# A change to a kernel

A Trainium2 kernel in raw Bass. Each change is traced through the code before it is run; then its result is given, and at the end why.

## The inputs

From the reference program:

~~~python
D_MODEL = 1024
BATCH = 1
SEQ = 512
DEPTH = 2
D_CONV = D_MODEL
CONV_WIDTH = 3
RET_HEADS = 4
RET_QK_DIM = 128
RET_V_DIM = 256
RET_QK = RET_HEADS * RET_QK_DIM
RET_V = RET_HEADS * RET_V_DIM
CHUNK = 128
ROPE_BASE = 10000.0
D_FF = 4 * D_MODEL
EPS = 1e-6
MAX_START = 1024
IN_SIZES = (D_CONV, D_CONV, D_CONV, RET_QK, RET_QK, RET_V, RET_V, D_MODEL, D_MODEL)
D_IN = 3 * D_CONV + 2 * RET_QK + 2 * RET_V + 2 * D_MODEL
DEPTH_2 = 1
GRID_W = 64
CTX_LEN = 256
N_MIXERS = 2
N_MOD = 6
NORM_EPS = 1e-6
NA_HEADS = 16
NA_HEAD_DIM = D_MODEL // NA_HEADS
NA_WIN_H = 8
NA_WIN_W = 16
HY_FILTER_WIDTH = 64
HY_EMB_DIM = 33
HY_BANDS = (HY_EMB_DIM - 1) // 2
HY_SHORT_WIDTH = 3
HY_DECAY_TARGET = 1e-2
HY_SHORT_DECAY_PCT = 0.3
HY_LONG_DECAY_PCT = 1.5
D_FF_2 = 2816
FFN_CONV_WIDTH = 3
_drawn_inputs = setup_inputs
def setup_inputs(seed=0):
    out = dict(first_inputs(seed))
    for name, value in second_inputs(seed + 1).items():
        if name != "x":
            out[name + "_2"] = value
    return out
def setup_inputs(seed=0):
    import zlib
    import numpy as np
    out = dict(_drawn_inputs(seed))
    spreads = {}
    factors = {'ret_norm': 6.576,
     'norm_final': 2.727,
     'l0_norm1_2': 7.842,
     'l0_na_q_gain_2': 8.0,
     'l0_na_k_gain_2': 8.0,
     'l0_na_rpb_2': 8.0,
     'l0_ffn_conv_b_2': 31.567,
     'l0_norm2_2': 8.0}
    for name, (base, spread) in spreads.items():
        noise = np.random.default_rng([zlib.crc32(name.encode()), seed]).standard_normal(out[name].shape)
        drawn = base * np.exp(spread * noise) if base else spread * noise
        out[name] = __import__('jax').numpy.asarray(drawn.astype(out[name].dtype))
    for name, factor in factors.items():
        out[name] = (out[name] * factor).astype(out[name].dtype)
    return out
~~~

## The kernel

This version passes the check below. Parts that the changes do not touch are left out, as marked.

~~~python
from contextlib import ExitStack
import numpy as np
import concourse.bass as bass
from concourse import mybir
F32 = mybir.dt.float32
F32R = mybir.dt.float32r
I32 = mybir.dt.int32
ACT = mybir.ActivationFunctionType
ALU = mybir.AluOpType
AX_X = mybir.AxisListType.X
P = 128
D = 1024
DT = D // P
S = 512
DEPTH = 2
EPS = 1e-6
RING = 4
BLK = DT * P
RH, RQK, RV = 4, 128, 256
# ... lines 20 to 22 left out
FF_GROUPS = FF // D
V_WIDE = 512
V_TILES = D // V_WIDE
QK_JOBS = 2 * RH
V_JOBS = RH * RV // P
G_JOBS = RH * RV // P
PAIR_JOBS = 2 * DT
CONV_JOBS = 3 * DT
O_JOBS = DT
JOB_V = 0
JOB_QK = JOB_V + V_JOBS
JOB_G = JOB_QK + QK_JOBS
JOB_RET = JOB_G + G_JOBS
JOB_CONV = JOB_RET + PAIR_JOBS
JOB_MIX = JOB_CONV + CONV_JOBS
JOB_O = JOB_MIX + PAIR_JOBS
JOB_FF = JOB_O + O_JOBS
FF_GROUP_JOBS = 2 * DT
LAYER_JOBS = JOB_FF + FF_GROUPS * FF_GROUP_JOBS
# ... lines 42 to 44 left out
TILE_OG = TILE_QK + QK_JOBS
# ... lines 46 to 53 left out
EV_MIX = EV_CONV + DT
EV_FF = EV_MIX + DT
EV_LAYER = EV_FF + FF_GROUPS * DT
# ... lines 57 to 65 left out
GRID_W, GRID_H = 64, S // 64
NH, HD = 16, 64
WIN = 16
CT = CTX // P
TILES = NH // 2
# ... lines 71 to 79 left out
HEAD_KEYS = S + CTX
# ... lines 81 to 95 left out
ATT_JOB = DEPTH * LAYER_JOBS
ATT_ROUND = ATT_JOB // RING
ATT_JOBS = 3 * TILES
WO_JOB = ATT_JOB + ATT_JOBS
WO_ROUND = WO_JOB // RING
WO_AHEAD = 4
FF2_ROUND = WO_ROUND + DT // RING
ATT_TILE = DEPTH * LAYER_TILES
ATT_EV = DEPTH * EV_LAYER
SH1, SC1, G1, SH2, SC2, G2 = range(6)
PAR_NORM1 = 0
PAR_NORM2 = PAR_NORM1 + DT
# ... lines 108 to 114 left out
PAR_KG = PAR_QG + 1
# ... lines 116 to 129 left out
def build(nc, x, ctx_in, weights, mod_weights, params, positions, decay, key_mask, rpb, block_ones, ident, out):
    ROUNDS = weights.shape[0] // RING
# ... lines 132 to 134 left out
    with ctx:
        sem = lambda name: ctx.enter_context(nc.semaphore(name))
        KB = 1024
# ... lines 138 to 148 left out
        w_raw = at("w_raw", 144 * KB, [RING, BLK])
        w_hi = at("w_hi", 160 * KB, [RING, BLK], F32R)
        w_lo = at("w_lo", 176 * KB, [RING, BLK], F32R)
# ... lines 152 to 207 left out
        w_hi_ready = sem("w_hi_ready")
        w_lo_ready = sem("w_lo_ready")
# ... lines 210 to 213 left out
        ss_ready = sem("ss_ready")
# ... lines 215 to 283 left out
        def job_of(T, kind):
            return ATT_JOB + 3 * T + ("k", "q", "v").index(kind)
# ... lines 286 to 292 left out
        def _(sp):
# ... lines 294 to 296 left out
            for q in range(RING):
                sp.dma_start(w_raw[:, q, :], weights[q]).then_inc(w_loaded[q], 16)
            def load_rounds(first, last):
                with sp.Fori(first, last) as i:
                    for q in range(RING):
                        sp.wait_ge(w_lo_ready, i * RING + (q - RING + 1))
                        sp.dma_start(w_raw[:, q, :], weights[i * RING + q]).then_inc(w_loaded[q], 16)
            load_rounds(1, ATT_ROUND)
            sp.wait_ge(jobs_done, ATT_JOB - FF_GROUP_JOBS + RING)
            sp.dma_start(ctx_sb[:, :, :], ctx_in).then_inc(ctx_loaded, 16)
            def load(n):
                sp.wait_ge(w_lo_ready, n - RING + 1)
                sp.dma_start(w_raw[:, n % RING, :], weights[n]).then_inc(w_loaded[n % RING], 16)
            def load_reach(head):
                if head + 2 < NH:
                    sp.wait_ge(bias_ready, head + 1)
                    sp.dma_start(toeplitz[:, head % 2, :], rpb[head + 2]).then_inc(toep_loaded[head % 2], 16)
            for n in range(ATT_JOB, ATT_JOB + 2 * RING - 1):
                load(n)
            for T in range(TILES):
                n = ATT_JOB + 3 * T + 2 * RING - 1
                load(n)
                load_reach(2 * T)
                load(n + 1)
                load_reach(2 * T + 1)
                load(n + 2)
            load(WO_JOB + 2 * RING - 1)
            load_rounds(WO_ROUND + 2, ROUNDS)
            for m in range(DT):
                sp.wait_ge(bank_free, ROUNDS * RING - DT + RING + m + 1)
                sp.dma_start(out[:, m, :], X[:, m, :]).then_inc(out_stored, 16)
# ... lines 328 to 342 stand in the diff
                pool.wait_ge(toep_loaded[head % 2], (head // 2 + 1) * 16)
                if head >= BIAS_SLOTS:
                    T, a = divmod(head - BIAS_SLOTS, 2)
                    pool.wait_ge(min_ready, 2 * STEPS * T + 2 * (STEPS - 1) + a + 1)
                for kind in range(3):
                    n = REAL_KEYS[kind]
                    o = (head % BIAS_SLOTS) * BIAS_LEN + kind * KEYS + REAL[kind].start
                    t = TOEPLITZ_OFF[kind]
                    last = nc.gpsimd.tensor_tensor(
# ... lines 352 to 369 stand in the diff
                for a, (l, r) in enumerate(((0, 0), (0, 1), (1, 0))):
                    mm = nc.tensor.matmul(dst, w[l], xs[r], start=start and a == 0, stop=stop and a == 2)
                return mm
            def job(n, q, hi, lo, tiles, kt=DT):
                pe.wait_ge(w_lo_ready, n + 1)
                pe.wait_ge(bank_free, n + 1)
                for k in range(kt):
                    if tiles is not None:
                        pe.wait_ge(tiles_ready, tiles + (k + 1))
                    mm = product(ps[:, q, :], (w_hi[:, q, k * P:(k + 1) * P], w_lo[:, q, k * P:(k + 1) * P]),
                                 (hi[:, k, :], lo[:, k, :]), k == 0, k == kt - 1)
                mm.then_inc(jobs_done, 1)
            def jobs(n0, count, hi, lo, tiles, kt=DT, before=None):
                with pe.Fori(0, count // RING) as i:
                    for q in range(RING):
                        if before is not None and q == 0:
                            pe.wait_ge(*before)
                        job(n0 + i * RING + q, q, hi, lo, tiles, kt)
            def norm_sum(v):
                pe.wait_ge(ss_ready, v + 1)
                nc.tensor.matmul(ps[:, NORM_BANK, :], ones[:, :], E[:, SUMSQ, :], start=True,
                                 stop=True).then_inc(ms_ready, 1)
            def value_jobs(n0, tiles):
                pe.wait_ge(bank_free, n0 + RING)
                for i in range(V_JOBS // RING):
                    for q in range(RING):
                        pe.wait_ge(w_lo_ready, n0 + i * RING + (q + 1))
                        for kk in range(V_TILES):
                            k = q * V_TILES + kk
                            pe.wait_ge(tiles_ready, tiles + (k + 1))
                            for t in range(TOK):
                                mm = product(ps[:, i * TOK + t, :],
                                             (H_hi[:, k, t * P:(t + 1) * P], H_lo[:, k, t * P:(t + 1) * P]),
                                             [w[:, q, kk * V_WIDE:(kk + 1) * V_WIDE] for w in (w_hi, w_lo)],
# ... lines 404 to 445 left out
            for L in range(DEPTH):
                n = L * LAYER_JOBS
                tiles = L * LAYER_TILES
                norm_sum(2 * L)
                value_jobs(n + JOB_V, tiles + TILE_H)
                jobs(n + JOB_QK, QK_JOBS, H_hi, H_lo, tiles + TILE_H)
                attention(L)
                jobs(n + JOB_G, G_JOBS, H_hi, H_lo, tiles + TILE_H, before=(dev_ready, L * RH + RH))
                with pe.Fori(0, PAIR_JOBS // RING) as i:
                    for q in range(RING):
                        if q % 2 == 0:
                            job(n + JOB_RET + i * RING + q, q, H_hi, H_lo, tiles + TILE_H)
                        else:
                            job(n + JOB_RET + i * RING + q, q, C_hi, C_lo, tiles + TILE_OG)
                jobs(n + JOB_CONV, CONV_JOBS, H_hi, H_lo, tiles + TILE_H)
                with pe.Fori(0, PAIR_JOBS // RING) as i:
                    for q in range(RING):
                        if q % 2 == 0:
                            job(n + JOB_MIX + i * RING + q, q, H_hi, H_lo, tiles + TILE_H)
                        else:
                            job(n + JOB_MIX + i * RING + q, q, B_hi, B_lo, tiles + TILE_BZ)
                jobs(n + JOB_O, O_JOBS, A_hi, A_lo, tiles + TILE_MIX)
                norm_sum(2 * L + 1)
                with pe.Fori(0, FF_GROUPS // 2) as g2:
                    for half, (hi, lo) in enumerate(((A_hi, A_lo), (C_hi, C_lo))):
                        g = g2 * 2 + half
                        ng = n + JOB_FF + g2 * (2 * FF_GROUP_JOBS) + half * FF_GROUP_JOBS
                        jobs(ng, DT, H_hi, H_lo, tiles + TILE_H2)
                        jobs(ng + DT, DT, hi, lo, tiles + TILE_FF + g2 * (2 * DT) + half * DT)
# ... lines 475 to 488 left out
            def weight_tiles(n, k):
                q = n % RING
                return w_hi[:, q, k * P:(k + 1) * P], w_lo[:, q, k * P:(k + 1) * P]
            def dense(T, kind, first, last):
                n = job_of(T, kind)
                if first == 0:
                    pe.wait_ge(w_lo_ready, n + 1)
# ... lines 496 to 501 left out
                for k in range(first, last):
# ... lines 503 to 506 left out
                if last == DT:
                    mm.then_inc(jobs_done, 1)
            def dense_ctx(T, kind):
                n = job_of(T, kind)
                pe.wait_ge(w_lo_ready, n + 1)
# ... lines 512 to 548 left out
            def scores(g):
# ... lines 550 to 556 left out
                first = (T % 2) * HEAD_KEYS + KEY0[i]
                for a, (l, r) in enumerate(((0, 0), (0, 1), (1, 0))):
                    for head in range(2):
                        rows = slice(HD * head, HD * head + HD)
                        mm = nc.tensor.matmul(
                            ps[:, SCORE_BANKS[head], :], (q_hi, q_lo)[l][rows, T % 2, i * P:(i + 1) * P],
                            (k_hi, k_lo)[r][rows, first:first + 2 * step].rearrange("p (a n) -> p a n", n=step)[:, :, 0:KEYS],
# ... lines 564 to 592 left out
            def output(m, first, last):
                if first == 0:
                    pe.wait_ge(w_lo_ready, WO_JOB + m + 1)
                    if m == 0:
                        pe.wait_ge(sq_ready["q"], TILES)
                    else:
                        pe.wait_ge(vt_ready, 2 * TILES)
                    if m == 3:
                        pe.wait_ge(v_ready, 2 * TILES)
                for k in range(first, last):
                    pe.wait_ge(o_split, k + 1)
                    mm = product(ps[:, m, :], weight_tiles(WO_JOB + m, k), (A_hi[:, k, :], A_lo[:, k, :]),
                                 k == 0, k == DT - 1)
                if last == DT:
# ... lines 607 to 626 left out
            for t in range(TILES):
                T, after = t + 1, t + 2
                for p in range(STEPS):
                    g = STEPS * t + p
                    turn(g, 0)
                    if T < TILES:
# ... lines 633 to 636 left out
                    if after < TILES:
# ... lines 638 to 641 left out
                    if t == TILES - 2 and p == 2:
                        output(0, 0, 2)
                    if t == TILES - 2 and p == 3:
                        output(0, 5, 6)
                        output(1, 0, 1)
                    if t == TILES - 1 and p == 0:
                        output(1, 4, 6)
                    if t == TILES - 1 and p == 1:
                        output(2, 3, 5)
                    if t == TILES - 1 and p >= 2:
                        output(3, 2 * p - 2, 2 * p)
                    turn(g, 1)
                    if g + 1 < TILES * STEPS:
# ... lines 655 to 657 left out
                    if T < TILES:
# ... lines 659 to 667 left out
                    if after < TILES:
# ... lines 669 to 679 left out
                    if t == TILES - 2 and p == 2:
                        output(0, 2, 5)
                        turn_values(T, 1)
                    if t == TILES - 2 and p == 3:
                        output(1, 1, 4)
                    if t == TILES - 1 and p == 0:
                        output(2, 0, 3)
                    if t == TILES - 1 and p == 1:
# ... lines 688 to 693 left out
            jobs(WO_JOB + WO_AHEAD, DT - WO_AHEAD, A_hi, A_lo, None)
            norm_sum(2 * DEPTH + 2)
            n, tile = FF2_ROUND * RING, ATT_TILE + 2 * DT
            for g, kt in enumerate(FF2_GROUPS):
                hi, lo = ((A_hi, A_lo), (B_hi, B_lo))[g % 2]
                jobs(n, 2 * kt, H_hi, H_lo, ATT_TILE + DT)
                jobs(n + 2 * kt, DT, hi, lo, tile, kt)
                n += 2 * kt + DT
                tile += kt
        @block.scalar
        def _(act):
            act.dma_start(par[:, :], params).then_inc(par_loaded, 16)
            act.dma_start(z_pos[:, :], positions).then_inc(par_loaded, 16)
            def ahead(r, q):
                s = (q + RING - 1) % RING
                m = r if q == 0 else r + 1
                if isinstance(m, int) and m >= ROUNDS:
# ... lines 711 to 713 left out
                nc.scalar.activation(w_hi[:, s, :], w_raw[:, s, :], ACT.Copy).then_inc(w_hi_ready, 1)
            def ahead_at(n):
                ahead(n // RING if n % RING == RING - 1 else n // RING - 1, (n + 1) % RING)
            def phase(r0, rounds, epilogue=None, per_body=1):
                with act.Fori(0, rounds // per_body) as i:
# ... lines 719 to 735 left out
            def first_high(q):
                act.wait_ge(w_loaded[q], 16)
                nc.scalar.activation(w_hi[:, q, :], w_raw[:, q, :], ACT.Copy).then_inc(w_hi_ready, 1)
# ... lines 739 to 757 left out
            for L in range(DEPTH):
                r = L * (LAYER_JOBS // RING)
                high_parts(2 * L)
                phase(r + JOB_V // RING, 1)
# ... lines 762 to 765 left out
                phase(r + JOB_V // RING + 1, (V_JOBS + QK_JOBS) // RING - 1)
# ... lines 767 to 775 left out
                phase(r + JOB_G // RING, G_JOBS // RING,
                      lambda r, i, s: evacuate(r, s, ACT.Sigmoid, Bf[:, s, :]))
                phase(r + JOB_RET // RING, PAIR_JOBS // RING, gates(Bf))
# ... lines 779 to 781 left out
                phase(r + JOB_CONV // RING, CONV_JOBS // RING, conv_in, per_body=3)
                phase(r + JOB_MIX // RING, PAIR_JOBS // RING, gates(Cf))
                phase(r + JOB_O // RING, O_JOBS // RING)
                root(2 * L + 1)
                high_parts(2 * L + 1)
                with act.Fori(0, FF_GROUPS) as g:
                    rg = r + JOB_FF // RING + g * (FF_GROUP_JOBS // RING)
                    act.wait_ge(mod_used, L * FF_GROUPS + g + 1)
                    act.dma_start(mod_w[:, :, :], mod_weights[L * FF_GROUPS + g]).then_inc(mod_loaded, 16)
                    phase(rg, DT // RING, lambda r, i, s: evacuate(r, s, ACT.Relu, E[:, s, :]))
                    phase(rg + DT // RING, DT // RING)
# ... lines 793 to 795 left out
            act.wait_ge(jobs_done, ATT_JOB + RING)
# ... lines 797 to 815 left out
            def projected(T, kind):
                if kind == "kc":
                    return ps[:, CTX_BANK, 0:CTX], k_lo_f[:, (T % 2) * HEAD_KEYS + S:(T % 2 + 1) * HEAD_KEYS]
                if kind == "k":
                    return ps[:, job_of(T, kind) % 2, :], k_lo_f[:, (T % 2) * HEAD_KEYS:(T % 2) * HEAD_KEYS + S]
                return ps[:, job_of(T, kind) % 2, :], q_lo_f[:, T % 2, :]
            def squares(T, kind):
# ... lines 823 to 825 left out
                else:
                    act.wait_ge(jobs_done, job_of(T, kind) + RING + 1)
# ... lines 828 to 852 left out
            ahead_at(ATT_JOB + 3)
# ... lines 854 to 860 left out
            ahead_at(ATT_JOB + 4)
            ahead_at(ATT_JOB + 5)
# ... lines 863 to 870 left out
            for t in range(TILES):
                T, after = t + 1, t + 2
                for p in range(STEPS):
                    g = STEPS * t + p
                    copy_turned(g, 0)
                    if p == 3 and after < TILES:
# ... lines 877 to 879 left out
                    if p == 1 and T < TILES:
                        if t == 0:
                            act.wait_ge(ctx_mm, 2)
                        ahead_at(job_of(after, "k"))
                    if g + 1 < TILES * STEPS:
                        for head in range(2):
                            exponential(g + 1, head)
                        if p == 0 and T < TILES:
# ... lines 888 to 890 left out
                    if p == 0 and T < TILES:
                        head_roots(T, "q")
                    if p == 3 and after < TILES:
                        head_roots(after, "kc")
                        head_roots(after, "k")
                    if T < TILES and p == 1:
                        ahead_at(job_of(after, "k") + 1)
                    if T < TILES and p == 2:
                        ahead_at(job_of(after, "k") + 2)
                    if t == TILES - 2 and p == 3:
                        ahead_at(WO_JOB + 3)
            for n in range(WO_JOB + RING, WO_JOB + DT + RING - 1):
# ... lines 903 to 905 left out
            r, m0 = FF2_ROUND, 0
            for g, kt in enumerate(FF2_GROUPS):
                def gate(r, i, s):
# ... lines 909 to 913 left out
                    m = i * 2 + (m0 + t)
# ... lines 915 to 917 left out
                phase(r, 2 * kt // RING, gate)
                if g < len(FF2_GROUPS) - 1:
                    phase(r + 2 * kt // RING, DT // RING)
                else:
                    for k in range(DT):
                        ahead(ROUNDS - DT // RING + k // RING, k % RING)
                r += (2 * kt + DT) // RING
                m0 += kt
        @block.vector
        def _(dve):
            fence = dve.drain
            V = nc.vector
            def split(whole, hi, lo, ready=tiles_ready):
                fence()
# ... lines 932 to 937 stand in the diff
                dve.wait_ge(jobs_done, r * RING + (q + 1 + RING))
            def sum_squares(m, first):
                fence()
                V.tensor_tensor(E[:, 0, :], X[:, m, :], X[:, m, :], ALU.mult)
                fence()
# ... lines 943 to 956 stand in the diff
                scaled(0)
# ... lines 958 to 964 stand in the diff
                add = V.tensor_tensor(X[:, m, :], X[:, m, :], ps[:, q, :], ALU.add)
                add.then_inc(bank_free, 1)
                if squares:
                    return sum_squares(m, first)
            V.memset(ones[:, :], 1.0)
            V.memset(eps[:, :], EPS)
            def add_square(m):
                fence()
                if m == 0:
                    return V.tensor_copy(E[:, SUMSQ, :], Hf[:, 0, :])
                return V.tensor_tensor(E[:, SUMSQ, :], E[:, SUMSQ, :], Hf[:, m, :], ALU.add)
            def rope_angles():
                dve.wait_ge(par_loaded, 32)
                V.tensor_copy(Cf[:, 0, :], z_pos[:, :])
# ... lines 979 to 995 left out
                                           op0=ALU.mult, op1=ALU.add)
                    fence()
                    if which == 0:
                        V.tensor_scalar(Cf[:, 2, :], Cf[:, 2, :], HALF_PI, None, ALU.add)
                        fence()
                    V.tensor_scalar(Cf[:, 4 + which, :], Cf[:, 2, :], PI_LOW, -PI_LOW, ALU.min, ALU.max)
                fence()
                V.tensor_scalar(Cf[P // 2:P, 5, :], Cf[P // 2:P, 5, :], -1.0, None, ALU.mult).then_inc(angles_ready, 1)
            pair_sum = lambda dst, a, b: V.tensor_tensor(Hf[:, dst:dst + 2, :], Hf[:, a:a + 2, :], Hf[:, b:b + 2, :], ALU.add)
            dve.wait_ge(x_squared, 2)
            pair_sum(0, 0, 2)
            dve.wait_ge(x_squared, X_PARTS)
            pair_sum(4, 4, 6)
            fence()
# ... lines 1010 to 1025 stand in the diff
                        fence()
                        V.tensor_scalar(small[:, 2:4], small[:, 0:2], -1.0 / RV, None, ALU.mult)
                        fence()
                        for h in range(2):
                            last = V.tensor_scalar(Cf[:, 0, h * RV:(h + 1) * RV], bank[:, h, :],
                                                   small[:, 2 + h:3 + h], None, ALU.add)
                        if i == 0:
# ... lines 1033 to 1042 stand in the diff
                        V.tensor_tensor(Cf[:, 0, :], ps[:, q, :], rope[:, 0, :], ALU.mult)
                        V.tensor_tensor(Cf[half:P, 1, :], ps[0:half, q, :], rope[0:half, 1, :], ALU.mult)
                        V.tensor_tensor(Cf[0:half, 1, :], ps[half:P, q, :], rope[half:P, 1, :],
                                        ALU.mult).then_inc(bank_free, 1)
                        fence()
# ... lines 1048 to 1053 stand in the diff
                    dve.wait_ge(sc_ready, L * (RH * TOK) + (u + 1))
                    if u >= 3:
                        dve.wait_ge(pv_done, L * (RH * TOK) + (u - 2))
                    V.tensor_tensor(st_tmp[:, u % 2, 0:n], ps[:, RET_BANKS[u % 3], 0:n], decay_sb[:, h, 0:n], ALU.mult)
                    split(st_tmp[:, u % 2, 0:n], ST[:, u % 3, 0, 0:n], ST[:, u % 3, 1, 0:n], st_ready)
                for i in range(G_JOBS // RING):
                    for q in range(RING):
                        m = i * RING + q
                        if m % 2 == 0:
                            dve.wait_ge(dev_ready, L * RH + (m // 2 + 1))
                            V.reciprocal(Af[:, m // 2, :], Af[:, m // 2, :])
                        fence()
                        dve.wait_ge(ev_ready, L * EV_LAYER + (EV_G + m + 1))
                        V.tensor_tensor(Bf[:, 4, :], Bf[:, q, :], ps[:, q, :], ALU.mult).then_inc(bank_free, 1)
                        V.scalar_tensor_tensor(out=Bf[:, 5, :], in0=Clf[:, m, :], scalar=column(PAR_RET + m, L),
                                               in1=Af[:, m // 2, :], op0=ALU.mult, op1=ALU.mult)
# ... lines 1070 to 1081 stand in the diff
                        s = 3 * t
                        rs = lambda s: r + JOB_CONV // RING + i * 3 + s // RING
                        m = i * RING + t
                        dve.wait_ge(ev_ready, L * EV_LAYER + i * RING + (EV_CONV + t + 1))
                        job_done(rs(s + 1), (s + 1) % RING)
                        V.tensor_tensor(z[:, t % 2, 2:S + 2], Cf[:, s % RING, :], ps[:, (s + 1) % RING, :],
                                        ALU.mult).then_inc(bank_free, 2)
                        fence()
                        V.tensor_scalar(Cf[:, 4, :], z[:, t % 2, 2:S + 2], column(PAR_CONV + 2 * DT, L, m), None, ALU.mult)
                        fence()
                        V.scalar_tensor_tensor(out=Cf[:, 5, :], in0=z[:, t % 2, 1:S + 1],
                                               scalar=column(PAR_CONV + DT, L, m), in1=Cf[:, 4, :],
                                               op0=ALU.mult, op1=ALU.add)
                        fence()
                        V.scalar_tensor_tensor(out=Cf[:, 4, :], in0=z[:, t % 2, 0:S],
# ... lines 1097 to 1106 stand in the diff
                        dve.wait_ge(ev_ready, L * EV_LAYER + i * 2 + (EV_MIX + q // 2 + 1))
                        job_done(r + JOB_MIX // RING + i, q + 1)
                        V.tensor_tensor(Cf[:, 4, :], Cf[:, q, :], ps[:, q + 1, :], ALU.mult).then_inc(bank_free, 2)
# ... lines 1110 to 1127 stand in the diff
                    for who, tiles, acc in ((1, MOD_CTX, ctx_acc[:, :, :]), (0, MOD_GROUP, mod_w[:, :, 0:P])):
                        if k == 0:
                            step = V.tensor_scalar(acc, mod_w[:, 0:tiles, 0:P], cond[:, 0, who:who + 1], None, ALU.mult)
                            fence()
                        else:
                            step = V.scalar_tensor_tensor(out=acc, in0=mod_w[:, 0:tiles, k * P:(k + 1) * P],
# ... lines 1134 to 1155 stand in the diff
                                par[:, bass.ds(lanes + PAR_BMOD, 2 * MOD_LAYER)], ALU.add)
                lanes = L * (2 * DT)
                V.tensor_tensor(mod_ctx[:, bass.ds(lanes, 2 * DT)], ps[:, MOD_BANK, 2 * MOD_LAYER:2 * MOD_LAYER + 2 * DT],
                                par[:, bass.ds(lanes + PAR_BCTX, 2 * DT)], ALU.add)
            def by_column(ap):
                return ap.rearrange("p (r c) -> p c r", c=GRID_W)
            def in_columns(ap):
                return ap.rearrange("p (c r) -> p c r", r=GRID_H)
            for a, (which, who, gain) in enumerate(((SC1, 0, PAR_N1), (SC1, 1, PAR_N1), (SC2, 0, PAR_N2))):
                fence()
                tiles = MOD_CTX if which < 2 else MOD_REST
                V.scalar_tensor_tensor(out=gains[:, a * DT:(a + 1) * DT].rearrange("p (g s) -> p g s", s=tiles),
                                       in0=all_of(which, who), scalar=1.0,
                                       in1=par[:, gain:gain + DT].rearrange("p (g s) -> p g s", s=tiles),
                                       op0=ALU.add, op1=ALU.mult)
# ... lines 1171 to 1174 left out
            for m in range(DT + 1):
# ... lines 1176 to 1179 left out
                if m:
                    dve.wait_ge(xn_squared, m)
                    last = add_square(m - 1)
            last.then_inc(ss_ready, 1)
            dve.wait_ge(ctx_squared, 1)
            V.tensor_reduce(ctx_sum[:, :], ctx_sq[:, :, :].rearrange("p k t -> p t k"), AX_X,
                            ALU.add).then_inc(ctx_ss_ready, 1)
            def adaptive(v, gain0, shift, columns_order):
                dve.wait_ge(rt_ready, v + 1)
                V.reciprocal(E[:, ROOT, :], E[:, ROOT, :])
                fence()
                def scaled(m):
                    src, rstd, dst = X[:, m, :], E[:, ROOT, :], Hlf[:, m, :]
                    if columns_order:
# ... lines 1194 to 1200 stand in the diff
                                           op1=ALU.subtract).then_inc(tiles_ready, 1)
                scaled(0)
# ... lines 1203 to 1209 stand in the diff
            fence()
            for m in range(DT + 1):
                if m < DT:
                    V.scalar_tensor_tensor(out=HC_lo_f[:, m, :], in0=ctx_sb[:, m, :],
                                           scalar=gains[:, DT + m:DT + m + 1], in1=ctx_root[:, :],
                                           op0=ALU.mult, op1=ALU.mult).then_inc(hc_scaled, 1)
                if m:
                    dve.wait_ge(hc_high, m)
                    V.scalar_tensor_tensor(out=HC_lo[:, m - 1, :], in0=HC_lo_f[:, m - 1, :],
                                           scalar=vector(SH1, m - 1, 1), in1=HC_hi[:, m - 1, :].bitcast(F32),
                                           op0=ALU.add, op1=ALU.subtract).then_inc(hc_ready, 1)
            V.memset(bias[:, BIAS_SLOTS * BIAS_LEN:], 0.0)
            for slot in range(BIAS_SLOTS):
                V.memset(bias[:, slot * BIAS_LEN + REAL[0].stop:slot * BIAS_LEN + KEYS], MASKED)
# ... lines 1224 to 1226 left out
            def item_parts(T, kind):
                if kind == "q":
                    return [x[:, T % 2, :] for x in (q_lo_f, q_hi, q_lo)]
                first = (T % 2) * HEAD_KEYS + (S if kind == "kc" else 0)
                return [x[:, first:first + (CTX if kind == "kc" else S)] for x in (k_lo_f, k_hi, k_lo)]
            def item_scaled(T, kind):
                root, gain = {"kc": (sq_kc, par[:, PAR_KG:PAR_KG + 1]), "k": (sq_k, par[:, PAR_KG:PAR_KG + 1]),
# ... lines 1234 to 1239 left out
                V.scalar_tensor_tensor(out=whole, in0=whole, scalar=gain, in1=root[:, :], op0=ALU.mult, op1=ALU.mult)
            def item_split(T, kind):
                whole, hi, lo = item_parts(T, kind)
                split(whole, hi, lo, item_ready[kind])
# ... lines 1244 to 1258 left out
            def values_out(T):
                n = job_of(T, "v")
                dve.wait_ge(jobs_done, n + RING + 1)
                V.tensor_copy(vt[:, :], ps[:, n % 2, :]).then_inc(vt_ready, 1)
                dve.wait_ge(ctx_mm, 2 * T + 2)
                V.tensor_copy(vt_ctx[:, :], ps[:, CTX_BANK, CTX:2 * CTX]).then_inc(vt_ready, 1)
            def values_turned(T, part):
                first, count = 4 * part, 4 - part
                dve.wait_ge(v_mm, 2 * T + part + 1)
                V.tensor_copy(v_sb[:, T % 2, first:first + count, :].rearrange("p a v -> p (a v)"),
                              ps[:, SUM_BANK, 0:count * P]).then_inc(v_ready, 1)
            def output(T):
                dve.wait_ge(weighed, 2 * T + 2)
                V.tensor_copy(A_hi[:, T, :], ps[:, OUT_BANK, :])
# ... lines 1273 to 1285 stand in the diff
            for t in range(TILES):
                T = t + 1
                for p in range(STEPS):
                    g = STEPS * t + p
                    if T < TILES:
                        if p == 0:
                            item_scaled(T, "kc")
                            item_split(T, "kc")
                    if g + 1 < TILES * STEPS:
# ... lines 1295 to 1300 stand in the diff
                        if p == 0:
# ... lines 1302 to 1312 stand in the diff
            for i in range(DT // RING):
                for q in range(RING):
                    m = i * RING + q
                    job_done(WO_ROUND + i, q)
# ... lines 1317 to 1327 stand in the diff
                    for t in range(2):
                        m = i * 2 + (m0 + t)
                        col = lambda tap: par[:, bass.ds(m + (PAR_CONV2 + tap * FF2_T), 1)]
                        fence()
                        dve.wait_ge(ev_ready, m * 2 + (ATT_EV + 1))
                        V.tensor_scalar(conv[:, t, :], gated[:, t, 1:S + 1], col(1), None, ALU.mult)
                        fence()
                        V.scalar_tensor_tensor(out=conv[:, t, :], in0=gated[:, t, 0:S], scalar=col(0), in1=conv[:, t, :],
                                               op0=ALU.mult, op1=ALU.add)
                        fence()
                        V.scalar_tensor_tensor(out=conv[:, t, :], in0=gated[:, t, 2:S + 2], scalar=col(2),
                                               in1=conv[:, t, :], op0=ALU.mult, op1=ALU.add).then_inc(conv_ready, 1)
                        dve.wait_ge(ev_ready, m * 2 + (ATT_EV + 2))
                        job_done(r + i, 2 * t + 1)
# ... lines 1342 to 1349 stand in the diff
                        job_done(r + i, q)
# ... lines 1351 to 1357 stand in the diff
def columns(v):
    return np.ascontiguousarray(v.reshape(-1, P).T)
def hybrid_stream(w_in, w_conv_out, w_ret_out, w_o, w_up, w_down):
    t = tiles_of(w_in)
    conv_b, conv_c, conv_u = t[0:DT], t[DT:2 * DT], t[2 * DT:3 * DT]
    at = 3 * DT
    qk = t[at:at + QK_JOBS]
    v = w_in[:, (at + QK_JOBS) * P:(at + QK_JOBS + V_JOBS) * P]
    v = v.reshape(-1, V_TILES, P, V_JOBS * P // V_WIDE, V_WIDE).transpose(3, 0, 2, 1, 4).reshape(-1, P, D)
    g = t[at + QK_JOBS + V_JOBS:at + QK_JOBS + V_JOBS + G_JOBS]
    gate_a, gate_b = t[-2 * DT:-DT], t[-DT:]
    both = lambda *parts: np.stack(parts, 1).reshape(-1, P, D)
    blocks = [v, qk, g, both(gate_b, tiles_of(w_ret_out)), both(conv_c, conv_u, conv_b),
              both(gate_a, tiles_of(w_conv_out)), tiles_of(w_o)]
# ... lines 1372 to 1381 left out
def attention_stream(w_qkv, w_o, w_up, w_down):
# ... lines 1383 to 1389 left out
    for kt in FF2_GROUPS:
        blocks.append(np.stack([g[m:m + kt], a[m:m + kt]], 1).reshape(-1, P, D))
        down = tiles_of(w_down[m * P:(m + kt) * P])
        blocks.append(np.pad(down, ((0, 0), (0, 0), (0, D - down.shape[2]))))
        m += kt
    return np.concatenate(blocks)
def key_masks():
    masks = []
    for tile, kind in ((0, 0), (1, 1), (3, 2)):
        qc = tile * (P // GRID_H) + np.arange(P) // GRID_H
        kc = (KEY0[tile] + np.arange(KEYS)) // GRID_H
        first = np.clip(qc - WIN // 2, 0, GRID_W - WIN)[:, None]
        masks.append(np.where((kc >= first) & (kc < first + WIN), 0.0, MASKED)[:, REAL[kind]])
# ... lines 1403 to 1454 left out
~~~

## The check

Each version is built for the chip and then run in the instruction-level simulator with its race detector on. The run must end, and the outputs must be finite and agree with the reference within bounds. A version can fail by a data race, a semaphore race, a deadlock, NaN or inf, wrong values, a read of memory that it has not written, or a refusal by the build. The simulator fills memory that was never written with NaN and refuses most reads of bytes that still belong to an earlier tile.

## Change 1, to the kernel above

~~~diff
--- before.py
+++ after.py
@@ -328,15 +328,6 @@
             sp.wait_ge(out_stored, 16 * DT)
         @block.gpsimd
         def _(pool):
-            def low(n, q):
-                pool.wait_ge(w_hi_ready, n + 1)
-                nc.gpsimd.tensor_tensor(w_lo[:, q, :], w_raw[:, q, :], w_hi[:, q, :].bitcast(F32),
-                                        ALU.subtract).then_inc(w_lo_ready, 1)
-            def low_rounds(first, last):
-                with pool.Fori(first, last) as i:
-                    for q in range(RING):
-                        low(i * RING + q, q)
-            low_rounds(0, ATT_ROUND)
             def head_biases(head):
                 if head < 2:
                     pool.wait_ge(bias_cleared, 1)
@@ -352,18 +343,9 @@
                         bias[:, o:o + n], mask_sb[:, MASK_OFF[kind]:MASK_OFF[kind] + n],
                         toeplitz[:, head % 2, t:t + n], ALU.subtract)
                 last.then_inc(bias_ready, 1)
-            for n in range(ATT_JOB, ATT_JOB + 3):
-                low(n, n % RING)
             pool.wait_ge(late_loaded, 16 * LATE)
-            for T in range(TILES):
-                n = ATT_JOB + 3 * T + 3
-                low(n, n % RING)
-                head_biases(2 * T)
-                low(n + 1, (n + 1) % RING)
-                head_biases(2 * T + 1)
-                low(n + 2, (n + 2) % RING)
-            low(WO_JOB + 3, 3)
-            low_rounds(WO_ROUND + 1, ROUNDS)
+            for head in range(NH):
+                head_biases(head)
         @block.tensor
         def _(pe):
             def product(dst, w, xs, start, stop):
@@ -932,6 +914,12 @@
                 V.tensor_copy(hi, whole)
                 fence()
                 V.tensor_tensor(lo, whole, hi.bitcast(F32), ALU.subtract).then_inc(ready, 1)
+            def low(n, q):
+                dve.wait_ge(w_hi_ready, n + 1)
+                V.tensor_tensor(w_lo[:, q, :], w_raw[:, q, :], w_hi[:, q, :].bitcast(F32),
+                                ALU.subtract).then_inc(w_lo_ready, 1)
+            def low_at(n):
+                low(n, n % RING)
             def column(base, L, m=0):
                 return par[:, bass.ds(L * PAR_LAYER + m + base, 1)]
             def job_done(r, q):
@@ -943,14 +931,14 @@
                 if first:
                     return V.tensor_copy(E[:, SUMSQ, :], E[:, 0, :])
                 return V.tensor_tensor(E[:, SUMSQ, :], E[:, SUMSQ, :], E[:, 0, :], ALU.add)
-            def norm(v, gain):
+            def norm(v, gain, first_lows=False):
                 dve.wait_ge(rt_ready, v + 1)
                 V.reciprocal(E[:, ROOT, :], E[:, ROOT, :])
                 fence()
                 def scaled(m):
                     V.scalar_tensor_tensor(out=Hlf[:, m, :], in0=X[:, m, :], scalar=gain(m),
                                            in1=E[:, ROOT, :], op0=ALU.mult, op1=ALU.mult).then_inc(h_scaled, 1)
-                def low(m):
+                def low_part(m):
                     dve.wait_ge(h_high, v * DT + (m + 1))
                     V.tensor_tensor(H_lo[:, m, :], Hlf[:, m, :], H_hi[:, m, :].bitcast(F32),
                                     ALU.subtract).then_inc(tiles_ready, 1)
@@ -958,7 +946,9 @@
                 for m in range(DT):
                     if m + 1 < DT:
                         scaled(m + 1)
-                    low(m)
+                    low_part(m)
+                    if first_lows and m in (1, 4):
+                        low_at(m // 3 + 1)
             def add_to_stream(r, i, q, squares=False, first=False):
                 job_done(r, q)
                 m = i * RING + q
@@ -1010,16 +1000,21 @@
             pair_sum(0, 0, 4)
             fence()
             V.tensor_tensor(E[:, SUMSQ, :], Hf[:, 0, :], Hf[:, 1, :], ALU.add).then_inc(ss_ready, 1)
+            low_at(0)
             for L in range(DEPTH):
                 r = L * (LAYER_JOBS // RING)
-                norm(2 * L, lambda m: column(PAR_NORM1 + m, L))
+                job0 = L * LAYER_JOBS
+                norm(2 * L, lambda m: column(PAR_NORM1 + m, L), L == 0)
                 if L == 0:
                     rope_angles()
                     dve.wait_ge(cond_sig, 1)
                     V.tensor_tensor(cond[:, :, :].rearrange("p k c -> p (k c)"), cond[:, :, :].rearrange("p k c -> p (k c)"),
                                     par[:, PAR_COND:PAR_COND + 2 * DT], ALU.mult)
                 for i in range(V_JOBS // RING):
-                    job_done(r + (JOB_V // RING + i), RING - 1)
+                    for q in range(RING):
+                        job_done(r + (JOB_V // RING + i), q)
+                        if i == 0 or q in (1, 2):
+                            low_at(job0 + (q + 3 if i == 0 else 8 + q))
                     for t in range(TOK):
                         bank = ps[:, i * TOK + t, :].rearrange("p (h v) -> p h v", v=RV)
                         V.tensor_reduce(small[:, 0:2], bank, AX_X, ALU.add)
@@ -1033,10 +1028,12 @@
                             last.then_inc(bank_free, 2)
                         cols = slice(i * 512, (i + 1) * 512)
                         split(Cf[:, 0, :], V_hi[:, t, cols], V_lo[:, t, cols])
+                        if t % 2:
+                            low_at(job0 + 7 + 4 * i + t // 2)
                 fence()
                 dve.wait_ge(sines_ready, 2)
                 dve.wait_ge(decay_loaded, 16)
-                with dve.Fori(0, QK_JOBS // RING) as i:
+                for i in range(QK_JOBS // RING):
                     for q in range(RING):
                         job_done(r + JOB_QK // RING + i, q)
                         half = P // 2
@@ -1048,6 +1045,8 @@
                         m = i * RING + q
                         V.tensor_tensor(Alf[:, m, :], Cf[:, 0, :], Cf[:, 1, :], ALU.add)
                         split(Alf[:, m, :], A_hi[:, m, :], A_lo[:, m, :])
+                        if m < 6:
+                            low_at(job0 + 13 + m)
                 for u in range(RH * TOK):
                     h, j = divmod(u, TOK)
                     n = S - j * P
@@ -1070,12 +1069,15 @@
                         fence()
                         V.tensor_tensor(Clf[:, m, :], Bf[:, 4, :], Bf[:, 5, :], ALU.mult)
                         split(Clf[:, m, :], C_hi[:, m, :], C_lo[:, m, :])
+                        low_at(job0 + JOB_G + m + 3)
                 with dve.Fori(0, PAIR_JOBS // RING) as i:
                     for q in range(0, RING, 2):
                         dve.wait_ge(ev_ready, L * EV_LAYER + i * 2 + (EV_RET + q // 2 + 1))
                         job_done(r + JOB_RET // RING + i, q + 1)
                         V.tensor_tensor(Alf[:, i * 2 + q // 2, :], Bf[:, q, :], ps[:, q + 1, :],
                                         ALU.mult).then_inc(bank_free, 2)
+                        for s in (q, q + 1):
+                            low(i * RING + (job0 + JOB_RET + s + 3), (s + 3) % RING)
                 V.memset(z[:, :, 0:2], 0.0)
                 with dve.Fori(0, DT // RING) as i:
                     for t in range(RING):
@@ -1097,10 +1099,13 @@
                                                scalar=column(PAR_CONV, L, m), in1=Cf[:, 5, :],
                                                op0=ALU.mult, op1=ALU.add)
                         fence()
+                        for a in (s, s + 1):
+                            low(i * (3 * RING) + (job0 + JOB_CONV + a + 3), (a + 3) % RING)
                         job_done(rs(s + 2), (s + 2) % RING)
                         V.tensor_tensor(Blf[:, m, :], Cf[:, 4, :], ps[:, (s + 2) % RING, :],
                                         ALU.mult).then_inc(bank_free, 1)
                         split(Blf[:, m, :], B_hi[:, m, :], B_lo[:, m, :])
+                        low(i * (3 * RING) + (job0 + JOB_CONV + s + 5), (s + 5) % RING)
                 with dve.Fori(0, PAIR_JOBS // RING) as i:
                     for q in range(0, RING, 2):
                         m = i * 2 + q // 2
@@ -1110,18 +1115,23 @@
                         fence()
                         V.tensor_tensor(Alf[:, m, :], Cf[:, 4, :], Alf[:, m, :], ALU.add)
                         split(Alf[:, m, :], A_hi[:, m, :], A_lo[:, m, :])
+                        for s in (q, q + 1):
+                            low(i * RING + (job0 + JOB_MIX + s + 3), (s + 3) % RING)
                 for i in range(O_JOBS // RING):
                     for q in range(RING):
                         last = add_to_stream(r + (JOB_O // RING + i), i, q, True, i == 0 and q == 0)
-                last.then_inc(ss_ready, 1)
+                        if i * RING + q == DT - 1:
+                            last.then_inc(ss_ready, 1)
+                        low_at(job0 + JOB_O + i * RING + q + 3)
                 norm(2 * L + 1, lambda m: column(PAR_NORM2 + m, L))
-                def ff_up(n_ev, hi, lo, lo_f):
+                def ff_up(n_ev, ng, hi, lo, lo_f):
                     with dve.Fori(0, DT // RING) as i:
                         for q in range(RING):
                             m = i * RING + q
                             dve.wait_ge(ev_ready, n_ev + i * RING + (q + 1))
                             V.tensor_tensor(lo_f[:, m, :], E[:, q, :], ps[:, q, :], ALU.mult).then_inc(bank_free, 1)
                             split(lo_f[:, m, :], hi[:, m, :], lo[:, m, :])
+                            low(i * RING + (ng + q + 3), (q + 3) % RING)
                 def mod_step(g, k):
                     if k == 0:
                         dve.wait_ge(mod_loaded, (L * FF_GROUPS + g + 1) * 16)
@@ -1134,22 +1144,24 @@
                                                           scalar=cond[:, k, who:who + 1], in1=acc,
                                                           op0=ALU.mult, op1=ALU.add)
                     return step
-                def ff_down(rg, g):
+                def ff_down(rg, ng, g):
                     last_group = g == FF_GROUPS - 1
                     for m in range(DT):
                         step = mod_step(g, m)
                         if m == DT - 1:
                             step.then_inc(mod_summed, 1)
                         last = add_to_stream(rg + m // RING, m // RING, m % RING, last_group, m == 0)
+                        if last_group and m == DT - 1:
+                            last.then_inc(ss_ready, 1)
+                        low_at(ng + m + 3)
                         if not last_group:
                             fence()
-                    if last_group:
-                        last.then_inc(ss_ready, 1)
                 for g in range(FF_GROUPS):
                     rg = r + (JOB_FF + g * FF_GROUP_JOBS) // RING
-                    ff_up(L * EV_LAYER + (EV_FF + g * DT),
+                    ng = job0 + JOB_FF + g * FF_GROUP_JOBS
+                    ff_up(L * EV_LAYER + (EV_FF + g * DT), ng,
                           *((A_hi, A_lo, Alf) if g % 2 == 0 else (C_hi, C_lo, Clf)))
-                    ff_down(rg + DT // RING, g)
+                    ff_down(rg + DT // RING, ng + DT, g)
                 dve.wait_ge(mod_used, L * FF_GROUPS + (FF_GROUPS + 1))
                 lanes = L * (2 * MOD_LAYER)
                 V.tensor_tensor(mod[:, bass.ds(lanes, 2 * MOD_LAYER)], ps[:, MOD_BANK, 0:2 * MOD_LAYER],
@@ -1194,7 +1206,7 @@
                         src, rstd, dst = by_column(src), by_column(rstd), in_columns(dst)
                     V.scalar_tensor_tensor(out=dst, in0=src, scalar=gains[:, gain0 + m:gain0 + m + 1], in1=rstd,
                                            op0=ALU.mult, op1=ALU.mult).then_inc(h_scaled, 1)
-                def low(m):
+                def low_part(m):
                     dve.wait_ge(h_high, (v - 1) * DT + (m + 1))
                     V.scalar_tensor_tensor(out=H_lo[:, m, :], in0=Hlf[:, m, :], scalar=vector(shift, m),
                                            in1=H_hi[:, m, :].bitcast(F32), op0=ALU.add,
@@ -1203,7 +1215,7 @@
                 for m in range(DT):
                     if m + 1 < DT:
                         scaled(m + 1)
-                    low(m)
+                    low_part(m)
             adaptive(2 * DEPTH + 1, 0, SH1, True)
             dve.wait_ge(ctx_rt_ready, 1)
             V.reciprocal(ctx_root[:, :], ctx_root[:, :])
@@ -1273,13 +1285,16 @@
                 fence()
                 V.tensor_tensor(A_lo[:, T, :], ps[:, OUT_BANK, :], A_hi[:, T, :].bitcast(F32),
                                 ALU.subtract).then_inc(o_split, 1)
+            low_at(ATT_JOB + 3)
             for kind in ("k", "q"):
                 item_scaled(0, kind)
                 item_split(0, kind)
             item_scaled(0, "kc")
             item_split(0, "kc")
             values_out(0)
+            low_at(ATT_JOB + 4)
             values_turned(0, 0)
+            low_at(ATT_JOB + 5)
             values_turned(0, 1)
             least(0)
             inverses(0)
@@ -1295,6 +1310,10 @@
                         least(g + 1)
                     if T < TILES and p == 2:
                         values_turned(T, 0)
+                    if T < TILES and p == 3:
+                        low_at(job_of(t + 2, "v"))
+                    if t == TILES - 1 and p == 0:
+                        low_at(WO_JOB + 3)
                     if g + 1 < TILES * STEPS:
                         inverses(g + 1)
                     if T < TILES:
@@ -1302,11 +1321,13 @@
                             item_scaled(T, "k")
                             item_split(T, "k")
                         if p == 1:
+                            low_at(job_of(t + 2, "k"))
                             values_out(T)
                             item_scaled(T, "q")
                             item_split(T, "q")
                         if p == 2:
                             values_turned(T, 1)
+                            low_at(job_of(t + 2, "q"))
                     if p == 3:
                         output(t)
             dve.sem_inc(bank_free, ATT_JOBS)
@@ -1317,11 +1338,14 @@
                     V.scalar_tensor_tensor(out=by_column(X[:, m, :]), in0=in_columns(ps[:, q, :]), scalar=vector(G1, m),
                                            in1=by_column(X[:, m, :]), op0=ALU.mult, op1=ALU.add).then_inc(bank_free, 1)
                     last = sum_squares(m, m == 0)
-            last.then_inc(ss_ready, 1)
+                    if m == DT - 1:
+                        last.then_inc(ss_ready, 1)
+                    else:
+                        low_at(WO_JOB + m + RING)
             V.memset(gated[:, :, 0:1], 0.0)
             V.memset(gated[:, :, S + 1:S + 2], 0.0)
             adaptive(2 * DEPTH + 2, 2 * DT, SH2, False)
-            r, m0 = FF2_ROUND, 0
+            r, m0, job0 = FF2_ROUND, 0, FF2_ROUND * RING
             for g, kt in enumerate(FF2_GROUPS):
                 hi, lo, lo_f = ((A_hi, A_lo, Alf), (B_hi, B_lo, Blf))[g % 2]
                 with dve.Fori(0, 2 * kt // RING) as i:
@@ -1342,8 +1366,11 @@
                         k = i * 2 + t
                         V.tensor_tensor(lo_f[:, k, :], conv[:, t, :], ps[:, 2 * t + 1, :], ALU.mult).then_inc(bank_free, 2)
                         split(lo_f[:, k, :], hi[:, k, :], lo[:, k, :])
+                        for a in (2 * t, 2 * t + 1):
+                            low(i * RING + (job0 + a + 3), (a + 3) % RING)
                 r += 2 * kt // RING
                 m0 += kt
+                job0 += 2 * kt
                 for i in range(DT // RING):
                     for q in range(RING):
                         m = i * RING + q
@@ -1351,7 +1378,10 @@
                         add = V.scalar_tensor_tensor(out=X[:, m, :], in0=ps[:, q, :], scalar=vector(G2, m),
                                                      in1=X[:, m, :], op0=ALU.mult, op1=ALU.add)
                         add.then_inc(bank_free, 1)
+                        if job0 + m + 3 < ROUNDS * RING:
+                            low_at(job0 + m + 3)
                 r += DT // RING
+                job0 += DT
 def tiles_of(w):
     k, m = w.shape
     return w.reshape(k // P, P, m // P, P).transpose(2, 1, 0, 3).reshape(m // P, P, k)
~~~

### Trace

1. Hunks in order.
- Pool loses `low`, `low_rounds` and all w_lo work; `head_biases` becomes a plain loop over NH.
- The vector queue gains `low(n, q)` and `low_at`: they wait on w_hi_ready, read w_raw and w_hi, write w_lo and increment w_lo_ready.
- `norm` renames its inner helper and gains `first_lows`.
- V, QK, G, RET, CONV, MIX, O, FF up and FF down each get lows. QK becomes a Python loop, and V waits for each job.
- The ss_ready increments move inside their loops.
- `adaptive` renames its helper.
- The attention prologue, attention loop, output projection and second feed-forward get lows, with a new `job0` counter.

2. Does every n occur once, in order? `wait_ge(w_lo_ready, n + 1)` is a count, so order matters. V_JOBS, QK and G are 8 each, PAIR 16, CONV 24, O 8, FF 4 × 16, so LAYER_JOBS = 152. Offsets: G 16, RET 24, CONV 40, MIX 64, O 80, FF 88.
- Start: low_at(0), then m = 1 gives 1 and m = 4 gives 2.
- V, i = 0: 3, 4, 5, 6, then t = 1 gives 7 and t = 3 gives 8. V, i = 1: q = 1, 2 give 9, 10, then 11, 12.
- QK: 13..18. G: 19..26. RET: 27..42. CONV: s = 0 gives 43, 44, 45; the last, i = 1, s = 9, gives 64, 65, 66. MIX: 67..82. O: 83..90.
- FF: group 0 up 91..98, down 99..106; group 3 down ends at 154.
- Layer 1 starts at 152 + 3 = 155 and ends at 306. No gap.

3. The tail. ATT_JOB = 304: prologue 307, 308, 309. For t = 0, p = 1, 2, 3 give 310, 311, 312. For t = 6 they give 328, 329, 330, which are WO_JOB + 0..2. t = 7, p = 0 gives 331. The projection gives 332..338 for m = 0..6. FF2_ROUND * RING = 336, so the next is 336 + 3 = 339; each down part continues at job0 + m + 3 and the last is cut by `< ROUNDS * RING`. The sequence is complete. Ring slots agree: every base is a multiple of 4, and CONV steps by 12.

4. Bytes. Low n overwrites the w_lo slot of job n - 4. Its wait on w_hi_ready follows the scalar queue's `ahead`, whose guard (lines 711 to 713) is left out. That order is what the Pool wait had, and the lows of a slot keep the same wait. The raw reload waits `w_lo_ready, i * RING + (q - RING + 1)`, which still counts completed reads of w_raw. One engine alone now increments w_lo_ready, so no two producers can meet one wait.

5. Operands: both inputs are SBUF [128, 1024] at the same partitions, and the output is F32R, the form `split` already writes on this engine. The Trainium skill's VectorE page warns about two SBUF inputs that start in different quadrants; these start in the same one. It also says that the end-of-op drain does not protect a same-engine read. No neighbour of a low reads w_lo on this queue, and existing fences between dependent operations remain.

6. Deadlock is the real question: the vector queue can now block where Pool could not. Low n needs the high part of n, taken to need job n - 4, which must not need later vector work.
- Before V: `dve.wait_ge(cond_sig, 1)` precedes low 3. Scalar round 0 prepares 3..6, needing jobs up to 2, whose lows 0..2 are done in `norm`. It cannot hang there.
- Low 8 (i = 0, t = 3) needs job 4, in banks 4..7; `value_jobs` waits bank_free only once, at its start, and low 4 is done.
- Low 12 needs job 8: low 8 done, H tiles ready, and bank_free has the eight from `last.then_inc(bank_free, 2)` over four t. Free.
- QK m = 3: low 16 needs job 12, which needs low 12 and the bank freed at m = 0. m = 5: low 18 needs job 14, whose bank was freed at m = 2. All earlier on this queue.

7. The lag-3 phases. G m: low 19 + m needs job 15 + m, the one before the job just consumed. RET, MIX and FF2 pairs: after jobs j, j + 1 the lows are j + 3, j + 4, needing j - 1 and j; lows through j + 2 exist when j + 1 is awaited. CONV: before `job_done(rs(s + 2)...)` low s + 2 exists from the previous triple, and s + 5 needs s + 1, done. O and FF down: low j + 3 needs j - 1. Scalar's `mod_used` wait before each group: the previous phase's round already prepares the first three jobs, and mod_summed is issued in down m = 7 before its low. Nothing circular.

8. ss_ready: at m = 7 `last` is the return of `sum_squares`, and the increment is attached before the final low. The same holds in the last FF group and in the projection. One increment each.

9. Attention loop. Does the tensor queue want a weight before the vector queue can reach it? Low 310 + 3t comes at p = 1 after `inverses(g + 1)`. The dense calls (lines 633 to 641, 659 to 679) are left out. The printed stand-ins are `output(0, 0, 2)` at t = 6, p = 2, which needs low 328 issued at p = 1; `output(1, 0, 1)` at p = 3 needs 329, issued at p = 2 after `values_turned(T, 1)`, whose `turn_values(T, 1)` is issued at p = 2; `output(2, 0, 3)` at t = 7, p = 0 needs 330, issued at t = 6, p = 3; output 3 at p = 2 needs 331, issued at p = 0. All precede. The scalar `ahead_at` calls sit no later than the matching vector step.

10. Loads against biases. `load_reach(2 * T)` waits `bias_ready, head + 1` before load(312 + 3T). Bias head 2T waits min_ready of an earlier tile, while low 312 + 3T comes at t = T, p = 3. With even two slots, tile T - 1 is finished by then. Can Pool now start biases too early over older bytes? Heads 0 and 1 wait `bias_cleared`, and the vector queue has by then passed low 306, hence w_hi_ready 307, the same frontier that Pool itself reached before. That suspicion closes.

11. Projection and FF2. Low WO_JOB + m + 4 needs job WO_JOB + m, just awaited. Job 332, awaited at m = 4, has its low from m = 0. FF2 opens with 336..338 ready. Names: `low` is no longer shadowed after both renames; `s`, `a`, `job0`, `ng` are set before use.

12. Weighing: numbering is gapless and each blocking low depends only on work already released in printed code. The riskiest access is the new w_lo write on the in-order vector queue, closed by `dve.wait_ge(w_hi_ready, n + 1)`. The residual risk is a cycle through the unseen dense placement. The forecast is a pass.

Verdict before the run: it passes the check (chance of passing: 83 in 100).

### Result

The version passed the check. It also gave the right result on a Trainium2 chip.

## Why change 1 passed

A near version deadlocked:

~~~text
DeadlockException: Deadlock detected!
simulate(): machine quiescent with 7 timeline(s) still parked — deadlock:
  Core 0: ACT waits for PE, PE waits for DVE, DVE waits for ACT.
  The program has branches, so an instruction said to be still to come may never run.
  Core 0: ACT is stuck at I-8176 (Activation, kernel.py:708): jobs_done (Sem106) is 23 and must be >= 24. PE I-1022 (Matmult, kernel.py:353) adds 1 on each pass of its loop, and PE is stuck in that loop at I-1099; 139 more instructions would add to it.
[cut]
~~~

From that version to this one (the hunks that bear on the fault; 11 others are left out):

~~~diff
--- before.py
+++ after.py
@@ -1004,5 +1004,5 @@
             for L in range(DEPTH):
                 r = L * (LAYER_JOBS // RING)
-                n = L * LAYER_JOBS
+                job0 = L * LAYER_JOBS
                 norm(2 * L, lambda m: column(PAR_NORM1 + m, L), L == 0)
                 if L == 0:
@@ -1070,5 +1070,5 @@
                         V.tensor_tensor(Clf[:, m, :], Bf[:, 4, :], Bf[:, 5, :], ALU.mult)
                         split(Clf[:, m, :], C_hi[:, m, :], C_lo[:, m, :])
-                        low_at(n + JOB_G + m + 3)
+                        low_at(job0 + JOB_G + m + 3)
                 with dve.Fori(0, PAIR_JOBS // RING) as i:
                     for q in range(0, RING, 2):
~~~

The place that could most easily break is the job number passed to `low_at`, because it sets both the w_lo slot and the value waited for. Inside the layer loop, after QK, the unchanged line `n = S - j * P` rebinds `n`. This version keeps the layer base in `job0`, so `low_at(job0 + JOB_G + m + 3)` at L = 0, m = 0 is low 19, waiting for w_hi_ready 20.

The near version kept the base in `n`. The last pass (j = 3, taking TOK as 4) leaves n = 512 - 384 = 128. Its first G call is then low 147, which waits for w_hi_ready 148.

The message fits. With the RING offset seen in `job_done`, jobs_done 23 means jobs 0 to 18 are done, and 18 is the last low issued before G. Job 19 needs w_lo_ready 20, and ACT waits for 24, which is job 19. So PE waits for DVE, DVE for ACT and ACT for PE. The DVE instruction is cut from the message, so low 147 as its stopping point is likely, not shown.

The rule comes from the code: an in-order queue must not wait for a high part that needs a job whose low it has yet to issue.

The trace in hindsight. Step 2 decided it: its recount from `job0` gives 19..26 in G, gapless, and steps 6 and 7 add that each low needs only released jobs. Step 11 checks that `job0` is set before use but never meets `n = S - j * P`.

False: step 6, "whose lows 0..2 are done in `norm`": `low_at(0)` is issued before the layer loop, so only lows 1 and 2 are in `norm`. Step 8, "The same holds in the last FF group and in the projection": at m = 7 the projection issues no low. Step 9, "output 3 at p = 2 needs 331", is not false but tests the wrong call: that call starts at k = 2, and the wait stands under `if first == 0`, in a call not printed. Step 10, "the same frontier that Pool itself reached before": Pool had also done low 307.

Steps 4, 9 and 10 rest partly on left-out lines (the `ahead` guard, dense calls, BIAS_SLOTS). The pass settles the doubt about a cycle there.

To carry over. When work numbered by a base variable is added at several places in a long loop body, search the whole body, unchanged lines included, for another assignment to that name, and compute the first wait value after it.
